# A change to a kernel

A Trainium2 kernel in Tile for eight cores. Each change is traced through the code before it is run; then its result is given, and at the end why.

## The inputs

From the reference program:

~~~python
D_MODEL = 1024
BATCH = 1
SEQ = 256
DEPTH = 1
SSM_GROUP = 16
N_SSM_GROUPS = 32
SSM_WIDTH = SSM_GROUP * N_SSM_GROUPS
SSM_STATE = 64
DT_MIN = 0.001
DT_MAX = 0.1
N_HEADS = 8
HEAD_DIM = 64
ATTN_WIDTH = N_HEADS * HEAD_DIM
MOBA_BLOCK = 256
MOBA_TOPK = 3
Q_CHUNK = 128
ROPE_THETA = 10000.0
D_FF = 2816
RMS_EPS = 1e-6
NEG_INF = -1e30
IN_WIDTH = SSM_WIDTH + 3 * ATTN_WIDTH + 2 * D_MODEL
kernel_name = "hybrid_s5_moba_macaron_block"
_drawn_inputs = setup_float32
def setup_float32(seed: int = 0) -> dict:
    key = jax.random.key(0)
    ks = iter(jax.random.split(key, 40))
    def nrm(shape, scale):
        return jax.random.normal(next(ks), shape, jnp.float32) * scale
    def gain(shape):
        return 1.0 + nrm(shape, 0.01)
    G, P, Hg = N_SSM_GROUPS, SSM_STATE, SSM_GROUP
    a_im_base = jnp.pi * jnp.arange(P, dtype=jnp.float32)
    return {
        "x": nrm((BATCH, SEQ, D_MODEL), 1.0),
        "ffn1_norm": gain((DEPTH, D_MODEL)),
        "ffn1_w_gate": nrm((DEPTH, D_MODEL, D_FF), D_MODEL ** -0.5),
        "ffn1_w_up": nrm((DEPTH, D_MODEL, D_FF), D_MODEL ** -0.5),
        "ffn1_w_down": nrm((DEPTH, D_FF, D_MODEL), D_FF ** -0.5),
        "mix_norm": gain((DEPTH, D_MODEL)),
        "w_in": nrm((DEPTH, D_MODEL, IN_WIDTH), D_MODEL ** -0.5),
        "ssm_a_re": -0.5 + nrm((DEPTH, G, P), 0.01),
        "ssm_a_im": a_im_base + nrm((DEPTH, G, P), 0.01),
        "ssm_b_re": nrm((DEPTH, G, P, Hg), (2.0 * Hg) ** -0.5),
        "ssm_b_im": nrm((DEPTH, G, P, Hg), (2.0 * Hg) ** -0.5),
        "ssm_c_re": nrm((DEPTH, G, Hg, P), (2.0 * P) ** -0.5),
        "ssm_c_im": nrm((DEPTH, G, Hg, P), (2.0 * P) ** -0.5),
        "ssm_d": nrm((DEPTH, SSM_WIDTH), 1.0),
        "ssm_log_dt": jax.random.uniform(next(ks), (DEPTH, G), jnp.float32, math.log(DT_MIN), math.log(DT_MAX)),
        "glu_w": nrm((DEPTH, SSM_WIDTH, SSM_WIDTH), SSM_WIDTH ** -0.5),
        "glu_b": nrm((DEPTH, SSM_WIDTH), 0.01),
        "w_branch_ssm": nrm((DEPTH, SSM_WIDTH, D_MODEL), SSM_WIDTH ** -0.5),
        "w_branch_attn": nrm((DEPTH, ATTN_WIDTH, D_MODEL), ATTN_WIDTH ** -0.5),
        "w_out": nrm((DEPTH, D_MODEL, D_MODEL), D_MODEL ** -0.5),
        "ffn2_norm": gain((DEPTH, D_MODEL)),
        "ffn2_w_gate": nrm((DEPTH, D_MODEL, D_FF), D_MODEL ** -0.5),
        "ffn2_w_up": nrm((DEPTH, D_MODEL, D_FF), D_MODEL ** -0.5),
        "ffn2_w_down": nrm((DEPTH, D_FF, D_MODEL), D_FF ** -0.5),
        "final_norm": gain((D_MODEL,)),
    }
def setup_float32(seed=0):
    import zlib
    import numpy as np
    out = dict(_drawn_inputs(seed))
    spreads = {}
    factors = {'ffn1_norm': 8.0,
     'mix_norm': 8.0,
     'ssm_a_re': 64.0,
     'ssm_a_im': 41.36,
     'ssm_b_re': 60.816,
     'ssm_b_im': 59.384,
     'ssm_c_re': 59.76,
     'ssm_c_im': 59.6,
     'ssm_log_dt': 43.208,
     'glu_b': 200.0,
     'ffn2_norm': 199.436,
     'final_norm': 184.773}
    for name, (base, spread) in spreads.items():
        noise = np.random.default_rng([zlib.crc32(name.encode()), seed]).standard_normal(out[name].shape)
        drawn = base * np.exp(spread * noise) if base else spread * noise
        out[name] = __import__('jax').numpy.asarray(drawn.astype(out[name].dtype))
    for name, factor in factors.items():
        out[name] = (out[name] * factor).astype(out[name].dtype)
    return out
def setup_inputs():
    return {k: jnp.asarray(v).astype(jnp.bfloat16) for k, v in setup_float32(0).items()}
~~~

## The kernel

This version passes the check below.

~~~python
import math
import ml_dtypes
import numpy as np
import concourse.bass as bass
import concourse.tile as tile
from concourse import mybir
from concourse.libnrt import PhysicalAddress, logical_to_physical_core_id
from concourse.replica_groups import get_dma_mask_from_physical
_N_CORES = 8
ALL = ("core_a", "core_b", "hbm")
BF = mybir.dt.bfloat16
F32 = mybir.dt.float32
AF = mybir.ActivationFunctionType
OP = mybir.AluOpType
AX = mybir.AxisListType
D = 1024
T = 256
KT = 8
FF = 352
NJ = 22
TC = 4
NB = T // TC
EPS = 1e-6
NEG = -1e30
MAGIC = 12582912.0
TWO_PI = 6.2831849
def input_shard_spec():
    col = (None, None, ALL)
    return {
        "ffn1_w_gate": col,
        "ffn1_w_up": col,
        "ffn1_w_down": col,
        "ffn2_w_gate": col,
        "ffn2_w_up": col,
        "ffn2_w_down": col,
        "mix_norm": (None, ALL),
        "ffn2_norm": (None, ALL),
        "final_norm": (ALL,),
        "ssm_a_re": (None, ALL, None),
        "ssm_a_im": (None, ALL, None),
        "ssm_b_re": (None, ALL, None, None),
        "ssm_b_im": (None, ALL, None, None),
        "ssm_c_re": (None, ALL, None, None),
        "ssm_c_im": (None, ALL, None, None),
        "ssm_d": (None, ALL),
        "ssm_log_dt": (None, ALL),
        "w_branch_ssm": col,
        "w_branch_attn": col,
        "w_out": col,
    }
def _rope_tables():
    d = np.arange(32, dtype=np.float64)
    inv = (10000.0 ** (-(2.0 * d) / 64.0)).astype(np.float32)
    pos = np.arange(T, dtype=np.float32)
    ang = (inv[:, None] * pos[None, :]).astype(np.float32)
    c = np.cos(ang)
    s = np.sin(ang)
    cos = np.concatenate([c, c, c, c], 0)
    sin = np.concatenate([-s, s, -s, s], 0)
    cos[:64] *= 0.125
    sin[:64] *= 0.125
    return np.ascontiguousarray(np.concatenate([cos, sin], 1).astype(ml_dtypes.bfloat16))
def kernel(tc, ins, outs):
    nc = tc.nc
    out = outs[0]
    V, S, G, PE, SP = nc.vector, nc.scalar, nc.gpsimd, nc.tensor, nc.sync
    groups = [list(range(8))]
    NK = TC + 1
    with (
        tc.sbuf_pool(name="c", bufs=1) as sb,
        tc.psum_pool(name="ps", bufs=1) as pp,
        tc.manual_schedule(),
    ):
        def sbt(shape, dt, name):
            return sb.tile(shape, dt, name=name)
        def bank(shape, dt, name):
            return pp.tile(shape, dt, name=name, tag="bank", bufs=6)
        def accb(shape, dt, name):
            return pp.tile(shape, dt, name=name, tag="acc", bufs=2)
        def tt(o, a, b, op, e=None):
            return (e or V).tensor_tensor(out=o, in0=a, in1=b, op=op)
        def ts(o, a, s1, op0, s2=None, op1=None, e=None):
            if op1 is None:
                return (e or V).tensor_scalar(out=o, in0=a, scalar1=s1, scalar2=None, op0=op0)
            return (e or V).tensor_scalar(out=o, in0=a, scalar1=s1, scalar2=s2, op0=op0, op1=op1)
        def mm(o, l, r, st, sp):
            return PE.matmul(o, lhsT=l, rhs=r, start=st, stop=sp)
        def after(dma, inst):
            tc.add_manual_dep(dma.ins, inst.ins.name, mybir.DependencyInfo(mybir.DependencyClass.Sync, mybir.DependencyReason.DATA), reason="load order")
        ones = sbt([128, 256], BF, "ones")
        identf = sbt([128, 128], F32, "identf")
        onesf = sbt([128, 128], F32, "onesf")
        ident = sbt([128, 128], BF, "ident")
        ident2f = sbt([128, 128], F32, "ident2f")
        ident4f = sbt([128, 128], F32, "ident4f")
        ident2 = sbt([128, 128], BF, "ident2")
        mask = sbt([128, 128], BF, "mask")
        epsc = sbt([128, 1], F32, "epsc")
        onec = sbt([128, 1], F32, "onec")
        scr = sbt([128, 16], F32, "scr")
        a_in = sbt([128, 2, 2], BF, "a_in")
        b_in = sbt([128, 2, 2, 16], BF, "b_in")
        c_in = sbt([64, 2, 2, 64], BF, "c_in")
        ldt = sbt([128, 2], BF, "ldt")
        d_in = sbt([128, 1], BF, "d_in")
        glub = sbt([128, 4], BF, "glub")
        g1 = sbt([128, KT], BF, "g1")
        gains = sbt([128, 2], BF, "gains")
        fgb = sbt([128, 128], BF, "fgb")
        x_sb = sbt([128, 2, D], BF, "x_sb")
        xo_sb = sbt([128, 2, 128], BF, "xo_sb")
        wg = [sbt([128, KT, FF], BF, f"wg{i}") for i in range(2)]
        wu = [sbt([128, KT, FF], BF, f"wu{i}") for i in range(2)]
        wd = [sbt([128, 11, 256], BF, f"wd{i}") for i in range(2)]
        win = sbt([128, KT, 4, 64], BF, "win")
        wga = sbt([128, KT, 2, 128], BF, "wga")
        glw = sbt([128, 4, 512], BF, "glw")
        wbs = sbt([128, 4, 128], BF, "wbs")
        wba = sbt([128, 4, 128], BF, "wba")
        wo = sbt([128, KT, 128], BF, "wo")
        rope = sbt([128, 2, T], BF, "rope")
        rope_d = nc.inline_tensor(_rope_tables(), name="rope_tab")
        Z = sbt([128, 2, TC, 2, 4, 16], BF, "Z")
        Gk = sbt([128, 2, 2, NK, 4, 16], BF, "Gk")
        sc = sbt([128, 2, 2, NB], F32, "sc")
        scz = sbt([128, 2, 2, NB], F32, "scz")
        SS = sbt([128, 2, 2, NB], BF, "SS")
        kk = sbt([128, NB], F32, "kk")
        kki = sbt([128, NB], mybir.dt.int32, "kki")
        hall = [sbt([128, 11, 2, T], BF, f"hall{i}") for i in range(2)]
        xg1 = sbt([128, KT, T], BF, "xg1")
        ssa_ = sbt([128, T], BF, "ssa")
        ssa = ssa_[0:8]
        yall = sbt([128, 4, T], BF, "yall")
        oall = sbt([128, 4, T], BF, "oall")
        mall = sbt([128, KT, T], BF, "mall")
        xg2 = sbt([128, KT, T], BF, "xg2")
        ssb_ = sbt([128, T], BF, "ssb")
        ssb = ssb_[0:8]
        xf = [sbt([128, KT, 128], BF, f"xf{h}") for h in range(2)]
        sf = [sbt([128, KT], F32, f"sf{h}") for h in range(2)]
        shared = [hall[0], hall[1], xg1, ssa_, yall, oall, mall, xg2, ssb_, xf[0], xf[1], sf[0], sf[1]]
        vw = ins["w_in"][0].rearrange("(p j) c -> p j c", j=KT)
        def load_w(i, nm, a, n):
            src = ins[f"ffn{i+1}_w_{nm}"][0].rearrange("(p j) c -> p j c", j=KT)
            return SP.dma_start(out=(wg if nm == "gate" else wu)[i][:, a:a + n], in_=src[:, a:a + n])
        def load_d(i, Rs=range(8), eng=None):
            vd = ins[f"ffn{i+1}_w_down"][0].rearrange("(R j q e) c -> R q j (e c)", R=8, j=11, q=16)
            return [(eng or SP).dma_start(out=wd[i][16 * R:16 * R + 16], in_=vd[R]) for R in Rs]
        def load_win(s):
            return SP.dma_start(out=win[:, :, (0, 2, 3, 1)[s], :], in_=vw[:, :, bass.ds(pid * 64 + 512 * s, 64)])
        def load_wga(s):
            return SP.dma_start(out=wga[:, :, s, :], in_=vw[:, :, bass.ds(pid * 128 + 2048 + 1024 * s, 128)])
        SP.dma_start(out=x_sb[:, 0, :], in_=ins["x"][0, 0:128, :])
        SP.dma_start(out=x_sb[:, 1, :], in_=ins["x"][0, 128:256, :])
        for a, n in ((0, 1), (1, 1), (2, 2), (4, 2), (6, 2)):
            load_w(0, "gate", a, n)
        for a in range(0, KT, 4):
            load_w(0, "up", a, 4)
        pid = SP.partition_id()
        vx = ins["x"][0].rearrange("(h p) d -> p h d", h=2)
        SP.dma_start(out=xo_sb[:], in_=vx[:, :, bass.ds(pid * 128, 128)])
        load_d(0)
        SP.dma_start(out=rope[:], in_=rope_d[:, :].rearrange("p (s t) -> p s t", s=2))
        for ci_, nm in enumerate(("re", "im")):
            SP.dma_start(out=b_in[:, ci_], in_=ins["ssm_b_" + nm][0].rearrange("a b h -> (a b) h").rearrange("(r q) h -> q r h", r=2))
        V.memset(ones[:], 1.0)
        V.memset(epsc[:], EPS)
        V.memset(onec[:], 1.0)
        V.memset(d_in[:], 0.0)
        G.memset(onesf[:], 1.0)
        G.affine_select(out=identf[:], in_=onesf[:], pattern=[[1, 128]], compare_op=OP.is_equal, fill=0.0, base=0, channel_multiplier=-1)
        G.dma_start(out=g1[:], in_=ins["ffn1_norm"][0].rearrange("(p j) -> p j", j=KT))
        vl = ins["ssm_log_dt"][0].rearrange("(r g) -> g r", g=2)
        for g in range(2):
            (G if g == 0 else S).dma_start(out=ldt[g * 64:(g + 1) * 64, :], in_=vl[g:g + 1, :].broadcast_to([64, 2]))
        for ci_, nm in enumerate(("re", "im")):
            (G if ci_ == 0 else S).dma_start(out=a_in[:, ci_, :], in_=ins["ssm_a_" + nm][0].rearrange("a b -> (a b)").rearrange("(r q) -> q r", r=2))
        nscr = [0]
        def warm_act(func, dep):
            i = nscr[0]
            nscr[0] += 1
            n = dep.shape[0]
            S.activation(out=scr[0:n, i:i + 1], in_=dep, func=func, scale=0.0, bias=onec[0:n, 0:1])
        def warm_pe(n, cols=256, dep=None):
            pw = bank([128, 256], F32, f"pw{nscr[0]}")
            nscr[0] += 1
            for i in range(n):
                mm(pw[:, 0:cols], ones[:, 0:128], (dep if dep is not None else ones[:])[:, 0:cols], True, True)
        V.memset(mask[:], 0.0)
        V.memset(scz[:], 1.0)
        V.memset(scz[:, :, :, 0:1], 0.0)
        V.memset(SS[:, :, :, 0:1], 0.0)
        G.iota(kki[:], pattern=[[1, NB]], base=0, channel_multiplier=0)
        G.affine_select(out=mask[:], in_=mask[:], pattern=[[-1, 128]], compare_op=OP.is_ge, fill=NEG, base=0, channel_multiplier=1)
        G.dma_start(out=gains[:, 0:1], in_=ins["mix_norm"][0].rearrange("(p o) -> p o", o=1))
        G.dma_start(out=d_in[0:64], in_=ins["ssm_d"][0].rearrange("(p o) -> p o", o=1))
        V.memset(Z[:], 0.0)
        V.memset(Gk[:], 0.0)
        V.tensor_copy(out=ident[:], in_=identf[:])
        ts(ident2[:], identf[:], 2.0, OP.mult)
        V.tensor_copy(out=kk[:], in_=kki[:])
        V.memset(ssa_[:].bitcast(F32), 0.0)
        V.memset(ssb_[:].bitcast(F32), 0.0)
        v_sb = sbt([128, 2, 128], BF, "v_sb")
        qr = sbt([128, T], BF, "qr")
        kr = sbt([128, T], BF, "kr")
        V.memset(v_sb[:, :, 64:128], 0.0)
        V.memset(qr[64:128].bitcast(F32), 0.0)
        V.memset(kr[64:128].bitcast(F32), 0.0)
        warm_pe(11)
        NS = 30
        with tc.collective(replica_groups=groups, shared_outs=[t[:] for t in shared], sems=NS) as cc:
            sems = list(cc.sems)
            def bcast(dst, src, pattern, **sizes):
                s = sems.pop(0)
                inc = cc.remote_dma_broadcast_einops(dst, src, remote_sem=s, repeat=pattern, sizes=sizes)
                tr = cc.last_trigger
                cc.wait_inc(s, inc, acquire=[dst])
                return tr
            def spread(dst, src, q, j):
                return bcast(dst, src, "R (q j) f -> S (R q) j f", q=q, j=j)
            def rsq(o, i):
                S.activation(out=o, in_=i, func=AF.Abs_reciprocal_sqrt, scale=1.0 / D, bias=epsc[0:o.shape[0], 0:1])
            def t(name, shape, dt=F32):
                return sbt(shape, dt, "s_" + name)
            ar, ai = a_in[:, 0, :], a_in[:, 1, :]
            dt_, ard, th, rr, th4, den, tmp, tmq, nr = [t(n, [128, 2]) for n in "dt ard th rr th4 den tmp tmq nr".split()]
            frr, fi, fa, fb = [t(n, [128, 2]) for n in "frr fi fa fb".split()]
            mk = t("mk", [128, 2, NK])
            ang, ra, ck = t("ang", [128, 2, 2, NK]), t("ra", [128, 2, 2, NK]), t("ck", [128, 2, 2, NK])
            nck = t("nck", [128, 2, NK])
            bang, rb = t("bang", [128, 2, 2, NB]), t("rb", [128, 2, 2, NB])
            EF = t("EF", [128, 2, 2 * NB], BF)
            bb = t("bb", [128, 2, 2, 16])
            t1, t2 = t("t1", [128, 2, 2, 16]), t("t2", [128, 2, 2, 16])
            q1, q2 = t("q1", [128, 2, 2, TC, 16]), t("q2", [128, 2, 2, TC, 16])
            r1, r2 = t("r1", [128, 2, 2, NK, 16]), t("r2", [128, 2, 2, NK, 16])
            cT, cs = t("cT", [128, 2, 64]), t("cs", [128, 2, 2, 16])
            Kt = t("Kt", [64, TC + 1, 64], BF)
            V.memset(Kt[:, 0], 0.0)
            ZT = t("ZT", [64, 2, TC, 2, 128], BF)
            wsw = sbt([128, KT, 2, 2, 32], BF, "wsw")
            def kb(n):
                return kk[:, 0:n].unsqueeze(1).broadcast_to([128, 2, n])
            def b2(ap, n):
                return ap.unsqueeze(2).broadcast_to([128, 2, n])
            def setup_a():
                tt(th[:], ai, dt_[:], OP.mult, e=G)
                tt(den[:], ar, ar, OP.mult, e=G)
                ts(th[:], th[:], 1.0 / (2.0 * math.pi), OP.mult, e=G)
                tt(tmp[:], ai, ai, OP.mult, e=G)
                ts(rr[:], th[:], MAGIC, OP.add, MAGIC, OP.subtract, e=G)
                tt(den[:], den[:], tmp[:], OP.add, e=G)
                tt(th[:], th[:], rr[:], OP.subtract, e=G)
                pass
            def setup_b():
                tt(ang[:, 1], kb(NK), b2(th[:], NK), OP.mult, e=G)
                ts(th4[:], th[:], float(TC), OP.mult, e=G)
                ts(ang[:, 0], ang[:, 1], 0.25, OP.add, e=G)
                ts(rr[:], th4[:], MAGIC, OP.add, MAGIC, OP.subtract, e=G)
                ts(ra[:], ang[:], MAGIC, OP.add, MAGIC, OP.subtract, e=G)
                tt(th4[:], th4[:], rr[:], OP.subtract, e=G)
                tt(ang[:], ang[:], ra[:], OP.subtract, e=G)
            def setup_b2():
                tt(bang[:, 1], kb(NB), b2(th4[:], NB), OP.mult, e=G)
                ts(bang[:, 0], bang[:, 1], 0.25, OP.add, e=G)
            def setup_cb0():
                for c in range(2):
                    tt(ck[:, c], ck[:, c], mk[:], OP.mult)
                ts(nck[:], ck[:, 1], -1.0, OP.mult)
            def setup_cb():
                ni = ck[:, 1, :, 1]
                ts(gm[:, 0:1], gains[:, 0:1], 0.5, OP.mult)
                ts(nr[:], ck[:, 0, :, 1], 1.0, OP.subtract)
                tt(tmq[:], ni, ai, OP.mult)
                tt(fb[:], ni, ar, OP.mult)
                tt(fa[:], nr[:], ar, OP.mult)
                tt(tmp[:], nr[:], ai, OP.mult)
                tt(fa[:], fa[:], tmq[:], OP.add)
                tt(fb[:], fb[:], tmp[:], OP.subtract)
                tt(frr[:], fa[:], den[:], OP.mult)
                tt(fi[:], fb[:], den[:], OP.mult)
            def b3(ap2):
                return ap2.unsqueeze(2).broadcast_to([128, 2, 16])
            def bk(ap, n):
                return ap.unsqueeze(2).broadcast_to([128, 2, n, 16])
            def kc(ap, n):
                return ap.unsqueeze(3).broadcast_to([128, 2, n, 16])
            PL = [(0, 1, OP.subtract), (1, 0, OP.add)]
            def setup_d():
                for c, (p, q, op) in enumerate(PL):
                    tt(t1[:, c], b3(frr[:]), b_in[:, p], OP.mult)
                    tt(t2[:, c], b3(fi[:]), b_in[:, q], OP.mult)
                for c, (p, q, op) in enumerate(PL):
                    tt(bb[:, c], t1[:, c], t2[:, c], op)
                for c, (p, q, op) in enumerate(PL):
                    tt(q1[:, c], bk(bb[:, p], TC), kc(ck[:, 0, :, 0:TC], TC), OP.mult)
                    tt(q2[:, c], bk(bb[:, q], TC), kc(ck[:, 1, :, 0:TC], TC), OP.mult)
                setup_d2(0)
            def setup_d2(pr, cs_=(0, 1)):
                for c in cs_:
                    p, q, op = PL[c]
                    for hf in range(2):
                        sl = slice(hf * 64, hf * 64 + 64)
                        tt(Z[sl, pr, :, c, 2 * pr + hf, :], q1[sl, c, pr], q2[sl, c, pr], op)
            def setup_c1():
                pc = bank([128, 2, 64], BF, "pc")
                for c in range(2):
                    PE.transpose(pc[:, c, :], c_in[:, c].rearrange("p a b -> p (a b)"), ident[0:64, 0:64])
                for hf in range(2):
                    sl = slice(hf * 64, hf * 64 + 64)
                    pv_ = pc[:].rearrange("p c (r g h) -> p c r g h", r=2, g=2)
                    S.activation(out=cs[sl], in_=pv_[sl, :, :, hf, :], func=AF.Copy)
            def setup_e():
                g0 = None
                for c in range(2):
                    i = tt(r1[:, c], bk(cs[:, 0], NK), kc(ck[:, 0] if c == 0 else nck[:], NK), OP.mult, e=G)
                    g0 = g0 or i
                    tt(r2[:, c], bk(cs[:, 1], NK), kc(ck[:, 1 - c], NK), OP.mult, e=G)
                return g0
            def setup_f(c, e, hfs=range(2)):
                for hf in hfs:
                    sl = slice(hf * 64, hf * 64 + 64)
                    for pr in range(2):
                        tt(Gk[sl, pr, c, :, 2 * pr + hf, :], r1[sl, c, pr], r2[sl, c, pr], OP.subtract, e=e)
            def setup_z(pr):
                pz = bank([128, TC, 128], BF, f"pz{pr}")
                for k in range(TC):
                    PE.transpose(pz[:, k, :], Z[:, pr, k].rearrange("p c a b -> p (c a b)"), ident[:])
                for c in range(2):
                    V.tensor_copy(out=ZT[:, pr, :, c], in_=pz[64 * c:64 * c + 64])
            def setup_k():
                pk = bank([128, TC, 64], F32, "pk")
                for c in range(2):
                    for pr in range(2):
                        zf = Z[:, pr].rearrange("p k c a b -> p (k c a b)")[:, 64 * c:64 * c + 128]
                        mm(pk[:], zf, Gk[:, pr, c, 0:TC].rearrange("p k a b -> p k (a b)"), c + pr == 0, c + pr == 2)
                    if c == 0:
                        mm(pk[:, 0], dI[:], ident[:, 0:64], False, False)
                return pk
            xT = sbt([128, KT, T], BF, "xT")
            ss0 = sbt([128, 2], F32, "ss0")
            junk = sbt([128, D], BF, "junk")
            junk2 = sbt([128, D], BF, "junk2")
            g1f = sbt([128, KT], F32, "g1f")
            gm = sbt([128, 2], F32, "gm")
            V.tensor_copy(out=g1f[:], in_=g1[:])
            dg = sbt([128, 2, 128], F32, "dg")
            perm = sbt([128, 128], BF, "perm")
            inv0 = sbt([128, T], F32, "inv0")
            xoT = sbt([128, T], BF, "xoT")
            S.activation(out=junk[:], in_=x_sb[:, 0, :], func=AF.Square, accum_out=ss0[:, 0:1])
            S.activation(out=dt_[:], in_=ldt[:], func=AF.Exp)
            S.activation(out=junk[:], in_=x_sb[:, 1, :], func=AF.Square, accum_out=ss0[:, 1:2])
            pts = []
            for h in range(2):
                pt = bank([128, KT, 128], BF, f"pt{h}")
                pts.append(pt)
                xv = x_sb[:, h, :].rearrange("p (c j) -> p j c", j=KT)
                for j in range(KT):
                    PE.transpose(pt[:, j, :], xv[:, j, :], ident[:])
            def evac(h, a, n):
                hs = slice(h * 128, (h + 1) * 128)
                tt(xT[:, a:a + n, hs], pts[h][:, a:a + n, :], g1f[:, a:a + n].unsqueeze(2).broadcast_to([128, n, 128]), OP.mult)
            evac(0, 0, 2)
            tt(ard[:], ar, dt_[:], OP.mult)
            tt(mk[:], kb(NK), b2(ard[:], NK), OP.mult)
            S.activation(out=mk[:], in_=mk[:], func=AF.Exp)
            setup_a()
            setup_b()
            setup_b2()
            for b_ in range(4):
                G.tensor_copy(out=perm[:, 32 * b_:32 * b_ + 32], in_=ident[:, 32 * (b_ ^ 1):32 * (b_ ^ 1) + 32])
            for ci_, nm in enumerate(("re", "im")):
                vc = ins["ssm_c_" + nm][0].rearrange("g h p -> (g h) p")
                G.dma_start(out=c_in[:, ci_], in_=vc.unsqueeze(1).broadcast_to([64, 2, 64]))
            for h in range(2):
                G.memset(xf[h][:], 1.0)
                G.memset(sf[h][:], 1.0)
            evac(1, 0, 2)
            evac(0, 2, 3)
            evac(1, 2, 3)
            evac(0, 5, 3)
            rsq(ss0[:], ss0[:])
            for j in range(5, 8):
                S.activation(out=xT[:, j, 128:256], in_=pts[1][:, j, :], func=AF.Copy, scale=g1f[:, j:j + 1])
            warm_act(AF.Silu, ss0[:, 0:1])
            for h in range(2):
                ts(dg[:, h], identf[:], ss0[:, h:h + 1], OP.mult)
            pinv = accb([128, T], F32, "pinv")
            def inv0_step():
                for h in range(2):
                    mm(pinv[:, h * 128:(h + 1) * 128], onesf[:], dg[:, h], True, True)
                V.tensor_copy(out=inv0[:], in_=pinv[:])
            M = [128, 128, 96]
            hl = [None]
            def ffn(i, xin, inv, gorder, hooks):
                if i == 0:
                    pg = [bank([128, T], F32, f"pg{i}{q}") for q in range(3)]
                    pu_ = [bank([128, T], F32, f"pu{i}{q}") for q in range(3)]
                else:
                    pgu = [bank([128, T], F32, f"p{'gu'[w]}{i}{q}") for q in range(3) for w in range(2)]
                    pg, pu_ = pgu[0::2], pgu[1::2]
                HV = ((0, 128), (128, 128))
                gs, us = [[sbt([128, T], BF if i == 1 else F32, f"{n}{i}{q}") for q in range(3)] for n in ("gs", "us")]
                gf = [sbt([128, T], F32, f"gf{i}{q}") for q in range(3)]
                hh = [sbt([128, T], BF, f"hh{i}{q}") for q in range(3)]
                def part(W, P_, q, k0, k1, a=0, n=T):
                    m = M[q]
                    for k in range(k0, k1):
                        mm(P_[q][0:m, a:a + n], W[:, k, 128 * q:128 * q + m], xin[:, k, a:a + n], k == 0, k == KT - 1)
                def f_g(q):
                    m = M[q]
                    tt(gf[q][0:m], pg[q][0:m], inv[0:m], OP.mult)
                    S.activation(out=gs[q][0:m], in_=gf[q][0:m], func=AF.Silu)
                def f_u(q):
                    m = M[q]
                    tt(us[q][0:m], gs[q][0:m], (invb if i == 1 else inv)[0:m], OP.mult)
                def send_h(q, a, n):
                    jj = M[q] // 32
                    tot = 0
                    s_h = None
                    for e in range(2):
                        if e == 0 or q > 0:
                            s_h = sems.pop(0)
                            tot = 0
                        tot += cc.remote_dma_broadcast_einops(hall[i][:, 4 * q:4 * q + jj, e, a:a + n], hh[q][e:M[q]:2, a:a + n], remote_sem=s_h,
                                                              repeat="R (j q) f -> S (R q) j f", sizes=dict(q=16, j=jj))
                        if q > 0:
                            cc.wait_inc(s_h, tot, acquire=[hall[i][:, 4 * q:4 * q + jj, e, a:a + n]])
                    if q == 0:
                        cc.wait_inc(s_h, tot, acquire=[hall[i][:, 4 * q:4 * q + jj, :, a:a + n]])
                def f_h(q, halves=((0, T),)):
                    m = M[q]
                    for a, n in halves:
                        hl[0] = tt(hh[q][0:m, a:a + n], us[q][0:m, a:a + n], pu_[q][0:m, a:a + n], OP.mult)
                        send_h(q, a, n)
                if gorder is None:
                    part(wg[i], pg, 0, 0, 8, 0, 128)
                    part(wu[i], pu_, 0, 0, 8, 0, 128)
                    hooks[0]()
                    part(wg[i], pg, 0, 0, 8, 128, 128)
                    part(wu[i], pu_, 0, 0, 8, 128, 128)
                    f_g(0)
                    tt(us[0][:], pu_[0][:], inv[:], OP.mult)
                    V.tensor_copy(out=invb[:], in_=inv[:])
                    tt(hh[0][:], gs[0][:], us[0][:], OP.mult)
                    send_h(0, 0, T)
                    part(wg[i], pg, 1, 0, 8)
                    f_g(1)
                    part(wu[i], pu_, 1, 0, 8)
                    tt(us[1][:], pu_[1][:], inv[:], OP.mult)
                    tt(hh[1][:], gs[1][:], us[1][:], OP.mult)
                    send_h(1, 0, T)
                    part(wg[i], pg, 2, 0, 8)
                    for h in range(2):
                        tt(gf[2][0:96, HS[h]], pg[2][0:96, HS[h]], inv[0:96, HS[h]], OP.mult)
                        S.activation(out=gs[2][0:96, HS[h]], in_=gf[2][0:96, HS[h]], func=AF.Silu)
                    part(wu[i], pu_, 2, 0, 8)
                    for h in range(2):
                        tt(us[2][0:96, HS[h]], gs[2][0:96, HS[h]], invb[0:96, HS[h]], OP.mult)
                    for h in range(2):
                        tt(hh[2][0:96, HS[h]], us[2][0:96, HS[h]], pu_[2][0:96, HS[h]], OP.mult)
                    send_h(2, 0, T)
                else:
                    for n, (w, q, k0, k1) in enumerate(gorder):
                        part((wg, wu)[w][i], (pg, pu_)[w], q, k0, k1)
                        if n in hooks:
                            hooks[n]()
                    f_g(0)
                    S.activation(out=ck[:], in_=ang[:], func=AF.Sin, scale=TWO_PI)
                    f_g(1)
                    V.reciprocal(den[:], den[:])
                    f_u(0)
                    f_h(0)
                    f_g(2)
                    setup_cb0()
                    f_u(1)
                    ts(rb[:], bang[:], MAGIC, OP.add, MAGIC, OP.subtract)
                    f_h(1)
                    tt(bang[:], bang[:], rb[:], OP.subtract, e=G)
                    f_u(2)
                    setup_cb()
                    f_h(2)
                return hl[0]
            HS = (slice(0, 128), slice(128, 256))
            def emit_x(pd, scale, gcol, dst, ssdst, name, mid=None, warm=0, hook=None, xs_in=None):
                pay = sbt([128, T], BF, name + "pay")
                sq = sbt([128, T], BF, name + "sq")
                xs = xs_in if xs_in is not None else sbt([128, T], F32, name + "xs")
                sqis = []
                def pay_sq(h):
                    ts(pay[:, HS[h]], pd[h][:], gm[:, gcol:gcol + 1], OP.mult)
                    sqis.append(S.activation(out=sq[:, HS[h]], in_=pd[h][:], func=AF.Square, scale=scale))
                    spread(dst[:, :, HS[h]], pay[:, HS[h]], 16, 8)
                ssr = sbt([1, T], BF, name + "ssr")
                ssi = []
                def ss_part(sl):
                    pss = bank([128, sl.stop - sl.start], F32, f"{name}pss{sl.start}")
                    mm(pss[:], ones[:, 0:128], sq[:, sl], True, True)
                    if mid:
                        ssi.append(sqis[1])
                        S.activation(out=ssr[:, sl], in_=pss[0:1], func=AF.Copy)
                    else:
                        ssi.append(V.tensor_copy(out=ssr[:, sl], in_=pss[0:1]))
                def ss_send(sl):
                    bcast(ssdst[:, sl], ssr[:, sl], "R o f -> S (R o) f")
                def xs_copy(h):
                    S.activation(out=xs[:, HS[h]], in_=pd[h][:], func=AF.Copy, scale=scale)
                if mid:
                    pre, post = mid
                    pay_sq(0)
                    pay_sq(1)
                    pre()
                    ss_part(slice(0, T))
                    ss_send(slice(0, T))
                    xs_copy(0)
                    xs_copy(1)
                    post()
                else:
                    pay_sq(0)
                    xs_copy(0)
                    pay_sq(1)
                    xs_copy(1)
                    warm_pe(warm, 128, pay[:])
                    ss_part(HS[0])
                    hook(0)
                    ss_send(HS[0])
                    ss_part(HS[1])
                    ss_send(HS[1])
                return xs, ssi[-1]
            gord = [(0, q, k0, k1) for k0, k1 in ((0, 1), (1, 2), (2, 4), (4, 5)) for q in range(3)]
            gord += [(0, 0, 5, 8), (0, 1, 5, 8), (1, 0, 0, 4), (0, 2, 5, 7), (1, 0, 4, 8), (0, 2, 7, 8), (1, 1, 0, 8), (1, 2, 0, 8)]
            hlast = ffn(0, xT, inv0, gord, {11: inv0_step})
            setup_c1()
            po = bank([128, T], BF, "po")
            for h in range(2):
                PE.transpose(po[:, h * 128:(h + 1) * 128], xo_sb[:, h, :], ident[:])
            S.activation(out=xoT[:], in_=po[:], func=AF.Copy)
            S.activation(out=EF[:], in_=bang[:].rearrange("p a b c -> p a (b c)"), func=AF.Sin, scale=TWO_PI)
            setup_e()
            L = load_win(0)
            after(L, hlast)
            load_win(3)
            setup_d()
            setup_d2(1, (0,))
            setup_f(0, G)
            df = sbt([128, 1], F32, "df")
            S.activation(out=df[:], in_=d_in[:], func=AF.Copy)
            dI = sbt([128, 128], BF, "dI")
            S.activation(out=dI[:], in_=identf[:], func=AF.Copy, scale=df[:, 0:1])
            warm_act(AF.Abs_reciprocal_sqrt, df[:, 0:1])
            pd1 = [accb([128, 128], F32, f"pd1{h}") for h in range(2)]
            def down1(h, cs_):
                for c in cs_:
                    mm(pd1[h][:], wd[0][:, c // 2, (c % 2) * 128:(c % 2) * 128 + 128], hall[0][:, c // 2, c % 2, HS[h]], c == 0, c == NJ - 1)
            warm_pe(2)
            down1(0, range(8))
            down1(1, range(8))
            for h in range(2):
                mm(pd1[h][:], ident2[:], xoT[:, HS[h]], False, False)
            for cs_ in (range(8, 16, 2), range(9, 16, 2), (16, 18, 20), (17, 19, 21)):
                for h in range(2):
                    down1(h, cs_)
            pks = []
            def x1_pre():
                setup_d2(1, (1,))
                setup_f(1, V, (0,))
                setup_f(1, G, (1,))
                setup_z(0)
            def x1_post():
                setup_z(1)
                pks.append(setup_k())
                tt(sc[:], scz[:], mk[:, :, TC:TC + 1].unsqueeze(1).broadcast_to([128, 2, 2, NB]), OP.mult, e=G)
                ts(ident4f[:], identf[:], 4.0, OP.mult, e=G)
            x1s, tr1 = emit_x(pd1, 0.5, 0, xg1, ssa, "x1", (x1_pre, x1_post))
            L = load_win(1)
            after(L, tr1)
            load_win(2)
            load_wga(0)
            SP.dma_start(out=glub[:], in_=ins["glu_b"][0].rearrange("(p j) -> p j", j=4))
            SP.dma_start(out=glw[:], in_=ins["glu_w"][0].rearrange("(p j) c -> p j c", j=4))
            load_wga(1)
            SP.dma_start(out=gains[:, 1:2], in_=ins["ffn2_norm"][0].rearrange("(p o) -> p o", o=1))
            SP.dma_start(out=wbs[:], in_=ins["w_branch_ssm"][0].rearrange("(p j) c -> p j c", j=4))
            SP.dma_start(out=wba[:], in_=ins["w_branch_attn"][0].rearrange("(p j) c -> p j c", j=4))
            pgt = [accb([128, T], F32, f"pgt{w}") for w in range(2)]
            gt = sbt([128, 2, T], F32, "gt")
            sg = sbt([128, 2, T], BF, "sg")
            def gates(w, k0=0, k1=KT):
                for k in range(k0, k1):
                    mm(pgt[w][:], wga[:, k, w, :], xg1[:, k, :], k == 0, k == KT - 1)
            pu = bank([128, T], F32, "pu")
            pinv1 = bank([128, T], F32, "inv1p")
            inv1 = sbt([128, T], F32, "inv1")
            uv_sb = sbt([128, NB, TC], BF, "uv_sb")
            uv2 = uv_sb[:].rearrange("p a b -> p (a b)")
            u_sb = uv_sb[0:64]
            def pu_mm(h, k0, k1):
                for k in range(k0, k1):
                    mm(pu[:, HS[h]], win[:, k, 0:2, :], xg1[:, k, HS[h]], k == 0, k == KT - 1)
            pu_mm(0, 0, 8)
            warm_pe(1)
            mm(pinv1[:], ones[:, 0:128], ssa_[:], True, True)
            rsq(inv1[:], pinv1[:])
            pu_mm(1, 0, 8)
            tt(uv2, pu[:], inv1[:], OP.mult)
            S.activation(out=Kt[:, 1:TC + 1], in_=pks[0][0:64], func=AF.Copy)
            warm_act(AF.Gelu_apprx_tanh, inv1[:, 0:1])
            pV = bank([128, 2, 2, NB], F32, "pV")
            for pr in range(2):
                for c in range(2):
                    for s_ in range(TC):
                        mm(pV[:, c, pr, :], ZT[:, pr, TC - 1 - s_, c, :], u_sb[:, :, s_], s_ == 0, s_ == TC - 1)
            py = bank([128, TC, NB], F32, "py")
            for tI in range(TC):
                for s_ in range(tI + 1):
                    mm(py[:, tI, :], Kt[:, tI - s_:tI - s_ + 2, :].rearrange("p k a -> p (k a)"), u_sb[:, :, s_], tI == 0 and s_ == 0, False)
            pv = bank([128, 2, 64], BF, "pv")
            for h in range(2):
                PE.transpose(pv[:, h, :], uv_sb[64:128].rearrange("p a b -> p (a b)")[:, HS[h]], ident[64:128, 64:128])
            q_sb = sbt([128, T], BF, "q_sb")
            pqk = bank([128, T], F32, "pqk")
            for k in range(KT):
                mm(pqk[:], win[:, k, 2:4, :], xg1[:, k, :], k == 0, k == KT - 1)
            S.activation(out=q_sb[:], in_=pqk[:], func=AF.Copy)
            pqs = bank([128, T], F32, "pqs")
            gates(0, 0, 4)
            mm(pqs[:], perm[:], q_sb[:], True, True)
            gates(0, 4)
            VE = sbt([128, 2, 2 * NB], BF, "VE")
            VF = sbt([128, 2, 2 * NB], BF, "VF")
            pVv = pV[:].rearrange("p c r j -> p c (r j)")
            def bc2(ap):
                return ap.unsqueeze(1).broadcast_to([128, 2, 2 * NB])
            tt(VE[:], pVv, bc2(EF[:, 0]), OP.mult)
            tt(VF[:], pVv, bc2(EF[:, 1]), OP.mult)
            W_ = sbt([128, 2, 2 * NB], BF, "W_")
            tt(W_[:, 0], VE[:, 0], VF[:, 1], OP.add)
            tt(W_[:, 1], VE[:, 1], VF[:, 0], OP.subtract)
            z_ = sbt([128, 2, 2 * NB], BF, "z_")
            V.tensor_tensor_scan(out=z_[:].rearrange("p a b -> p (a b)"), data0=sc[:].rearrange("p a b c -> p (a b c)"),
                                 data1=W_[:].rearrange("p a b -> p (a b)"), initial=0.0, op0=OP.mult, op1=OP.add)
            qa = sbt([128, T], BF, "qa")
            qb = sbt([128, T], BF, "qb")
            rn = sbt([128, 2, T], BF, "rn")
            for s_ in range(2):
                tt(rn[:, s_], rope[:, s_], inv1[:], OP.mult, e=G)
            tt(qa[:], q_sb[:], rn[:, 0], OP.mult, e=G)
            ts(ident2f[:], identf[:], 2.0, OP.mult, e=G)
            ZE = sbt([128, 2, 2 * NB], BF, "ZE")
            ZF = sbt([128, 2, 2 * NB], BF, "ZF")
            tt(ZE[:], z_[:], bc2(EF[:, 0]), OP.mult)
            tt(ZF[:], z_[:], bc2(EF[:, 1]), OP.mult)
            zr = lambda Z_, c: Z_[:, c].rearrange("p (r j) -> p r j", r=2)[:, :, 0:NB - 1]
            tt(SS[:, 0, :, 1:NB], zr(ZE, 0), zr(ZF, 1), OP.subtract)
            tt(SS[:, 1, :, 1:NB], zr(ZF, 0), zr(ZE, 1), OP.add)
            tt(qb[:], pqs[:], rn[:, 1], OP.mult)
            tt(kr[0:64], qa[64:128], qb[64:128], OP.add)
            tt(qr[0:64], qa[0:64], qb[0:64], OP.add)
            V.tensor_copy(out=v_sb[:, :, 0:64], in_=pv[:])
            glubh = sbt([128, 4], F32, "glubh")
            ts(glubh[:], glub[:], 0.5, OP.mult)
            for tI in range(TC):
                for pr in range(2):
                    for c in range(2):
                        mm(py[:, tI, :], Gk[:, pr, c, tI:tI + 2].rearrange("p k a b -> p (k a b)"), SS[:, c, pr, :], False, tI == TC - 1 and pr == 1 and c == 1)
            y_sb = sbt([64, NB, TC], BF, "y_sb")
            gy = S.activation(out=y_sb[:], in_=py[64:128].rearrange("p a b -> p b a"), func=AF.Gelu_apprx_tanh)
            try_ = spread(yall[:], y_sb[:].rearrange("p a b -> p (a b)"), 16, 4)
            L = SP.dma_start(out=wo[:], in_=ins["w_out"][0].rearrange("(p j) c -> p j c", j=KT))
            after(L, gy)
            load_w(1, "gate", 0, 4)
            load_w(1, "gate", 4, 2)
            load_w(1, "gate", 6, 2)
            gates(1, 0, 3)
            P = sbt([128, 2, T], BF, "P")
            nmx = sbt([128, 2], F32, "nmx")
            sm = sbt([128, 2], F32, "sm")
            pSs = [bank([128, T], F32, f"pS{h}") for h in range(2)]
            mm(pSs[0][:, 0:128], qr[:, 0:128], kr[:, 0:128], True, False)
            mm(pSs[0][:, 0:128], ident[:], mask[:], False, True)
            mm(pSs[1][:, 0:128], qr[:, 128:256], kr[:, 0:128], True, True)
            mm(pSs[1][:, 128:256], qr[:, 128:256], kr[:, 128:256], True, False)
            mm(pSs[1][:, 128:256], ident[:], mask[:], False, True)
            gates(1, 3)
            for h in range(2):
                nk = 128 * (h + 1)
                V.tensor_reduce(out=nmx[:, h:h + 1], in_=pSs[h][:, 0:nk], axis=AX.X, op=OP.max, negate=True)
                S.activation(out=P[:, h, 0:nk], in_=pSs[h][:, 0:nk], func=AF.Exp, bias=nmx[:, h:h + 1], accum_out=sm[:, h:h + 1])
            yg = sbt([128, 4, T], BF, "yg")
            tz = sbt([128, 4, T], BF, "tz")
            pzs = []
            def glu_mm(j2, j0=0, j1=4):
                if j0 == 0:
                    pzs.append(bank([128, T], F32, f"pzz{j2}"))
                for j in range(j0, j1):
                    mm(pzs[j2][:], glw[:, j, :].rearrange("p (q c) -> p c q", c=4)[:, j2, :], yall[:, j, :], j == 0, j == 3)
            def tz_(j2):
                S.activation(out=tz[:, j2], in_=pzs[j2][:], func=AF.Tanh, bias=glubh[:, j2:j2 + 1], scale=0.5)
            def yg_(j2):
                return V.scalar_tensor_tensor(out=yg[:, j2], in0=tz[:, j2], scalar=1.0, in1=yall[:, j2], op0=OP.add, op1=OP.mult)
            pT = bank([128, 2, T], BF, "pT")
            PT = sbt([128, 2, T], BF, "PT")
            def nrm(h):
                nk = 128 * (h + 1)
                V.reciprocal(sm[:, h:h + 1], sm[:, h:h + 1])
                ts(P[:, h, 0:nk], P[:, h, 0:nk], sm[:, h:h + 1], OP.mult)
            def trp(h):
                for kt in range(h + 1):
                    PE.transpose(pT[:, kt, HS[h]], P[:, h, kt * 128:(kt + 1) * 128], ident[:])
            po_ = [bank([128, 128], F32, f"po_{h}") for h in range(2)]
            o_sb = sbt([64, T], BF, "o_sb")
            for w in range(2):
                tt(gt[:, w], pgt[w][:], inv1[:], OP.mult)
            nrm(0)
            nrm(1)
            glu_mm(0)
            tz_(0)
            S.activation(out=sg[:, 0], in_=gt[:, 0], func=AF.Tanh, scale=0.5)
            trp(0)
            glu_mm(1)
            tz_(1)
            S.activation(out=sg[:, 1], in_=gt[:, 1], func=AF.Tanh, scale=0.5)
            V.tensor_copy(out=PT[:, 0, HS[0]], in_=pT[:, 0, HS[0]])
            trp(1)
            mm(po_[0][:], v_sb[:, 0], PT[:, 0, HS[0]], True, True)
            gpt = V.tensor_copy(out=PT[:, :, HS[1]], in_=pT[:, :, HS[1]])
            go = ts(o_sb[:, HS[0]], po_[0][0:64], 2.0, OP.mult)
            spread(oall[:, :, HS[0]], o_sb[:, HS[0]], 16, 4)
            glu_mm(2)
            mm(po_[1][:], v_sb[:, 0], PT[:, 0, HS[1]], True, False)
            mm(po_[1][:], v_sb[:, 1], PT[:, 1, HS[1]], False, True)
            go = yg_(0)
            ts(o_sb[:, HS[1]], po_[1][0:64], 2.0, OP.mult)
            spread(oall[:, :, HS[1]], o_sb[:, HS[1]], 16, 4)
            after(load_w(1, "up", 0, 4), go)
            tz_(2)
            yg_(1)
            glu_mm(3)
            for h in range(2):
                S.activation(out=tz[:, 3, HS[h]], in_=pzs[3][:, HS[h]], func=AF.Tanh, bias=glubh[:, 3:4], scale=0.5)
            yg_(2)
            px2 = [accb([128, 128], F32, f"px2{h}") for h in range(2)]
            pa = [bank([128, 128], F32, f"pa{h}") for h in range(2)]
            pb = [bank([128, 128], F32, f"pb{h}") for h in range(2)]
            m1 = sbt([128, T], BF, "m1")
            m2 = sbt([128, T], BF, "m2")
            mg = sbt([128, T], BF, "mg")
            def yg3(h):
                V.scalar_tensor_tensor(out=yg[:, 3, HS[h]], in0=tz[:, 3, HS[h]], scalar=1.0, in1=yall[:, 3, HS[h]], op0=OP.add, op1=OP.mult)
            def pb_mm(h):
                for j in range(4):
                    mm(pb[h][:], wba[:, j, :], oall[:, j, HS[h]], j == 0, j == 3)
            def merge(h):
                V.scalar_tensor_tensor(out=m1[:, HS[h]], in0=sg[:, 0, HS[h]], scalar=1.0, in1=pa[h][:], op0=OP.add, op1=OP.mult)
                V.scalar_tensor_tensor(out=m2[:, HS[h]], in0=sg[:, 1, HS[h]], scalar=1.0, in1=pb[h][:], op0=OP.add, op1=OP.mult)
                r_ = tt(mg[:, HS[h]], m1[:, HS[h]], m2[:, HS[h]], OP.add)
                spread(mall[:, :, HS[h]], mg[:, HS[h]], 16, 8)
                return r_
            yg3(0)
            yg3(1)
            for j in range(3):
                for h in range(2):
                    mm(pa[h][:], wbs[:, j, :], yg[:, j, HS[h]], j == 0, False)
            mm(pa[0][:], wbs[:, 3, :], yg[:, 3, HS[0]], False, True)
            pb_mm(0)
            merge(0)
            warm_act(AF.Abs_reciprocal_sqrt, sg[:, 1, 0:1])
            mm(pa[1][:], wbs[:, 3, :], yg[:, 3, HS[1]], False, True)
            pb_mm(1)
            for h in range(2):
                mm(px2[h][:], ident4f[:], x1s[:, HS[h]], True, False)
            tmg = merge(1)
            after(load_w(1, "up", 4, 2), tmg)
            load_w(1, "up", 6, 2)
            warm_pe(9, 128, dep=mg[:, HS[0]])
            for h in range(2):
                for k in range(KT):
                    mm(px2[h][:], wo[:, k, :], mall[:, k, HS[h]], False, k == KT - 1)
            ts(gm[:, 1:2], gains[:, 1:2], 0.25, OP.mult)
            x2s = sbt([128, T], F32, "x2xs")
            pd2 = [accb([128, 128], F32, f"pd2{h}") for h in range(2)]
            x2hi = sbt([128, 128], BF, "x2hi")
            x2lo = sbt([128, 128], BF, "x2lo")
            def pd2_split():
                V.tensor_copy(out=x2hi[:], in_=x2s[:, HS[1]])
                tt(x2lo[:], x2s[:, HS[1]], x2hi[:], OP.subtract)
            def pd2_res(h):
                if h == 1:
                    mm(pd2[1][:], x2hi[:], ident2[:], False, False)
                    mm(pd2[1][:], x2lo[:], ident2[:], False, False)
                    return
                mm(pd2[h][:], x2s[:, HS[h]], ident2f[:], h == 0, False)
            _, tr2 = emit_x(px2, 0.25, 1, xg2, ssb, "x2", None, 2, pd2_res, x2s)
            pd2_split()
            L = load_d(1)[0]
            after(L, tr2)
            SP.dma_start(out=fgb[:], in_=ins["final_norm"].rearrange("(o p) -> o p", o=1).broadcast_to([128, 128]))
            def inv2_step():
                for h in range(2):
                    mm(p2[h][:], ones[:, 0:128], ssb_[:, HS[h]], True, True)
                    rsq(inv2t[:, HS[h]], p2[h][:])
            p2 = [bank([128, 128], F32, f"inv2p{h}") for h in range(2)]
            inv2t = sbt([128, T], F32, "inv2")
            invb = sbt([128, T], BF, "inv2b")
            ffn(1, xg2, inv2t, None, {0: inv2_step})
            def down2(h, cs_):
                for c in cs_:
                    mm(pd2[h][:], hall[1][:, c // 2, c % 2, HS[h]], wd[1][:, c // 2, (c % 2) * 128:(c % 2) * 128 + 128], h == 1 and c == 0, c == NJ - 1)
            warm_act(AF.Abs_reciprocal_sqrt, inv2t[:, 0:1])
            for cs_ in (range(8), range(8, 16, 2), range(9, 16, 2), (16, 18, 20), (17, 19, 21)):
                for h in range(2):
                    down2(h, cs_)
                if cs_[0] == 8:
                    pd2_res(1)
            pay = sbt([128, T], BF, "x3pay")
            ssl = sbt([128, 2], F32, "ssl")
            sq3 = sbt([128, 128], F32, "x3sq")
            for h in range(2):
                S.activation(out=sq3[:], in_=pd2[h][:], func=AF.Square, scale=0.5, accum_out=ssl[:, h:h + 1])
                V.scalar_tensor_tensor(out=pay[:, HS[h]], in0=pd2[h][:], scalar=0.5, in1=fgb[:], op0=OP.mult, op1=OP.mult)
            fsem = [sems.pop(0) for _ in range(4)]
            for arm in tc.SwitchCoreId([mybir.EngineType.Pool], n=512):
                r = arm.logical % _N_CORES
                first = arm.logical - r
                node = arm.node_id_4
                phys = [logical_to_physical_core_id(first + k, node) for k in range(_N_CORES)]
                dst = PhysicalAddress.from_phys(phys[0], node_id=node)
                masks = [get_dma_mask_from_physical(p_, dst.phys) for p_ in phys]
                total = sum(m.bit_count() for m in masks)
                parts = [(a_, b_) for h in range(2) for a_, b_ in ((sf[h][:, r:r + 1], ssl[:, h:h + 1]), (xf[h][:, r], pay[:, HS[h]]))]
                for k, (a_, b_) in enumerate(parts):
                    cc.remote_dma(a_, b_, remote_sem=fsem[k], pid=dst.pnc, routing_id=dst.rid, dma_engine_mask=masks[r])
                if r == 0:
                    for k in range(4):
                        cc.wait_inc(fsem[k], total, acquire=[(sf, xf)[k % 2][k // 2][:]])
            ss3 = sbt([128, 2], F32, "ss3")
            inv3 = sbt([128, 2], F32, "inv3")
            of = sbt([128, 2, KT, 128], BF, "of")
            for h in range(2):
                S.activation(out=sq3[:, 0:KT], in_=sf[h][:], func=AF.Copy, accum_out=ss3[:, h:h + 1])
                rsq(inv3[:, h:h + 1], ss3[:, h:h + 1])
            for h, cuts in ((0, (0, 4, 8)), (1, (0, 4, 8))):
                for a, b, eng in zip(cuts, cuts[1:], (SP, SP)):
                    ts(of[:, h, a:b], xf[h][:, a:b], inv3[:, h:h + 1], OP.mult)
                    eng.dma_start(out=out[0, HS[h], a * 128:b * 128], in_=of[:, h, a:b].rearrange("p a b -> p (a b)"))
            SP.clobber_nop([SP.lower_ap(t[:]) for t in (ssl, pay)])
            SP.keepalive_nop([SP.lower_ap(t[:]) for t in (hall[0], hall[1], xg1, ssa_, yall, oall, mall, xg2, ssb_, wd[1], wu[1], wg[1], sf[0], sf[1], xf[0], xf[1])])
~~~

## The check

Each version is built for the chip and then run in the instruction-level simulator with its race detector on. The run must end, and the outputs must be finite and agree with the reference within bounds. A version can fail by a data race, a semaphore race, a deadlock, NaN or inf, wrong values, a read of memory that it has not written, or a refusal by the build. The simulator fills memory that was never written with NaN and refuses most reads of bytes that still belong to an earlier tile. Tile gives a tile its slot at its first write; tiles of one tag take their slots in the order in which the code first writes them, while other ready work may be reordered; a deadlock over slots is found when the kernel is built. The race detector takes semaphore waits and drains, with what follows from them, as order. Queue order serves between TensorE's matmuls and transposes, except in the row-tile case below; on another engine it does not order a compute instruction's write after an earlier compute instruction's read, whatever the distance. It also counts as data races, when nothing orders them, two engines on one PSUM bank and 32-partition quadrant, reads included; two matmuls from different row tiles of one tiling mode into one bank and quadrant; and two Pool instructions in which different Q7 cores both read or both write the same 16 partitions, the cores being counted from each operand's start partition. A wait on an engine's compute instruction covers its earlier compute instructions. Most reads of SBUF or PSUM bytes last written under another tensor's name are refused, padding included.

## Change 1, to the kernel above

~~~diff
--- before.py
+++ after.py
@@ -674,7 +674,6 @@
             load_w(1, "gate", 0, 4)
             load_w(1, "gate", 4, 2)
             load_w(1, "gate", 6, 2)
-            gates(1, 0, 3)
             P = sbt([128, 2, T], BF, "P")
             nmx = sbt([128, 2], F32, "nmx")
             sm = sbt([128, 2], F32, "sm")
@@ -684,7 +683,7 @@
             mm(pSs[1][:, 0:128], qr[:, 128:256], kr[:, 0:128], True, True)
             mm(pSs[1][:, 128:256], qr[:, 128:256], kr[:, 128:256], True, False)
             mm(pSs[1][:, 128:256], ident[:], mask[:], False, True)
-            gates(1, 3)
+            gates(1)
             for h in range(2):
                 nk = 128 * (h + 1)
                 V.tensor_reduce(out=nmx[:, h:h + 1], in_=pSs[h][:, 0:nk], axis=AX.X, op=OP.max, negate=True)
@@ -712,8 +711,7 @@
                     PE.transpose(pT[:, kt, HS[h]], P[:, h, kt * 128:(kt + 1) * 128], ident[:])
             po_ = [bank([128, 128], F32, f"po_{h}") for h in range(2)]
             o_sb = sbt([64, T], BF, "o_sb")
-            for w in range(2):
-                tt(gt[:, w], pgt[w][:], inv1[:], OP.mult)
+            tt(gt[:, 0], pgt[0][:], inv1[:], OP.mult)
             nrm(0)
             nrm(1)
             glu_mm(0)
@@ -722,10 +720,11 @@
             trp(0)
             glu_mm(1)
             tz_(1)
-            S.activation(out=sg[:, 1], in_=gt[:, 1], func=AF.Tanh, scale=0.5)
             V.tensor_copy(out=PT[:, 0, HS[0]], in_=pT[:, 0, HS[0]])
             trp(1)
             mm(po_[0][:], v_sb[:, 0], PT[:, 0, HS[0]], True, True)
+            tt(gt[:, 1], pgt[1][:], inv1[:], OP.mult)
+            S.activation(out=sg[:, 1], in_=gt[:, 1], func=AF.Tanh, scale=0.5)
             gpt = V.tensor_copy(out=PT[:, :, HS[1]], in_=pT[:, :, HS[1]])
             go = ts(o_sb[:, HS[0]], po_[0][0:64], 2.0, OP.mult)
             spread(oall[:, :, HS[0]], o_sb[:, HS[0]], 16, 4)
~~~

### Trace

1. The hunks in order.
 - Hunk 1 removes `gates(1, 0, 3)`, three matmuls into `pgt[1]` (tag "acc") placed before the score matmuls.
 - Hunk 2 turns `gates(1, 3)` into `gates(1)`: k = 0..7 into `pgt[1]`, after the five `pSs` matmuls.
 - Hunk 3 replaces the loop over `w` by `tt(gt[:, 0], pgt[0][:], inv1[:], OP.mult)` alone.
 - Hunk 4 moves `tt(gt[:, 1], ...)` and the tanh into `sg[:, 1]` below the first `po_[0]` matmul. No shape, semaphore or DMA changes.

2. Accumulation flags of `pgt[1]`. `gates(w, k0=0, k1=KT)` issues `mm(pgt[w][:], wga[:, k, w, :], xg1[:, k, :], k == 0, k == KT - 1)`. With defaults, k=0 starts, k=3 is a middle one, k=7 stops. Before, 0..2 and 3..7 gave the same eight. Each product appears once and the start comes first; the sum is the same.

3. Does the "acc" rotation of two slots change? First writes in code order: `pinv`, `pd10`, `pd11`, `pgt0`, `pgt1`, `px20`, `px21`, `pd20`, `pd21`. `pgt1` is first written by `gates(1)` k=0, which now comes later, but still after `gates(0, 0, 4)` and before `px2` at `mm(px2[h][:], ident4f[:], ...)`. Order by tag is unchanged. `pgt1` takes the slot of `pd10` or `pd11`, whose readers (`xs_copy`, `pay_sq`) are far earlier.

4. Could `px2` now wait for a slot in a cycle? `px20` needs the release of `pgt0`, read by `gt[:, 0]`; `px21` that of `pgt1`, last read by the moved `gt[:, 1]`. That Vector op stands well before the first `px2` matmul, which follows `merge(0)`. Its inputs are `pgt[1]` (PE, before `glu_mm(0)`) and `inv1` (old). Nothing there depends on `px2`, so this wait resolves.

5. "bank" tag, six slots: is its order touched? Bank tiles here are `pSs0`, `pSs1`, then `pzz0`, `pT`, `pzz1`, `po_0`, `pzz2`, `po_1`, `pzz3`, `pa`, `pb`. The diff moves no write into any of them. The `pSs` matmuls issue three PE matmuls sooner, but need `qr`, `kr`, which depend on `qa`, `qb`, `pqs`; none of these reads `pgt[1]`. `pSs` slots need the release of older banks, such as `pqk`, `pV`, `pqs`, whose readers are Vector and Scalar ops above. `py` is released by the Gelu, already issued.

6. In-order engine cycle check, as `tc.manual_schedule()` suggests code order. Vector: after `yg`-free code come `gt[:, 0]`, `nrm(0)`, `nrm(1)`, copy of `PT[:, 0, HS[0]]`, `gt[:, 1]`, copy of `PT[:, :, HS[1]]`. The first copy needs `trp(0)` on PE, which needs `nrm(0)`: earlier. The `po_[0]` matmul needs that copy and comes after `trp(1)`. `gt[:, 1]` needs only PE work and `inv1`, both far above. The second copy needs `trp(1)`, also issued. Scalar: `tz_(0)`, `sg[:, 0]`, `tz_(1)`, `sg[:, 1]`, then `tz_(2)`. `sg[:, 1]` waits for `gt[:, 1]`, which waits for nothing on Scalar after `tz_(1)`. Every edge points backward.

7. Who reads `sg[:, 1]`? `merge(h)` reads `sg[:, 1, HS[h]]` and `warm_act(AF.Abs_reciprocal_sqrt, sg[:, 1, 0:1])` reads a column. Both stand after the moved tanh, so RAW edges are traced. `gt[:, 1]` is written once, immediately before its read. No uninitialised bytes.

8. Bank conflict between Vector on `pgt[1]` and PE? `gates(1)` ends with k=7 before `gt[:, 1]`; the "acc" tile has its own bank, and the next writer there is `px2`, through the release. Tile's tracking, which serialises same-bank pairs of engines within a tensor, covers the write-to-read edge. `pT` is read by the first copy while `trp(1)` writes columns 128:256 of the same bank: both instructions keep their former order, and that tracking serialises them too. The `pgt[0]` read waits for `gates(0, 4)`.

9. Does the moved work disturb DMA ordering? `go` is reassigned by `go = yg_(0)`, then `after(load_w(1, "up", 0, 4), go)`; both stand. `wga[:, :, 1]` was loaded by `load_wga(1)`, and `xg1` acquired earlier by `wait_inc`; the later matmuls read them while no writer remains. Weight loads of `wg[1]` touch another tensor.

10. Operand legality: `tt(gt[:, 1], pgt[1][:], inv1[:])` has one PSUM input and one SBUF input, fp32 output in SBUF, unchanged. The Trainium skill's PSUM page allows VectorE one PSUM tensor input. Tanh use on Scalar keeps its neighbours `tz_`, both Tanh, so values are unaffected.

11. Weighing: the change is a reordering with the same arithmetic. The riskiest new access is the late `gt[:, 1]` read of `pgt[1]` ahead of `px21` taking that slot; it is closed by its place before `merge(0)` and the first `px2` matmul, with the release gating that write. The forecast is that it passes.

Verdict before the run: it passes the check (chance of passing: 95 in 100).

### Result

The version passed the check.

## Why change 1 passed

A near version read memory that it had not written, or went out of bounds:

~~~text
concourse.bass_interp.WorkerFailure: Worker process crashed during simulation: 1 (exit code 1), 2 (exit code 1), 3 (exit code 1), 4 (exit code 1), 5 (exit code 1), 6 (exit code 1), 7 (exit code 1), 8 (exit code 1)
Worker 1 raised RuntimeError: Attempt to read data for sbuf tensor gt_596 (id: 122) accessed memory that's uninitialized
(The other workers' errors are in this exception's `raised`, and on stderr.)
~~~

From that version to this one:

~~~diff
--- before.py
+++ after.py
@@ -721,9 +721,9 @@
             glu_mm(1)
             tz_(1)
-            S.activation(out=sg[:, 1], in_=gt[:, 1], func=AF.Tanh, scale=0.5)
             V.tensor_copy(out=PT[:, 0, HS[0]], in_=pT[:, 0, HS[0]])
             trp(1)
             mm(po_[0][:], v_sb[:, 0], PT[:, 0, HS[0]], True, True)
             tt(gt[:, 1], pgt[1][:], inv1[:], OP.mult)
+            S.activation(out=sg[:, 1], in_=gt[:, 1], func=AF.Tanh, scale=0.5)
             gpt = V.tensor_copy(out=PT[:, :, HS[1]], in_=pT[:, :, HS[1]])
             go = ts(o_sb[:, HS[0]], po_[0][0:64], 2.0, OP.mult)
~~~

The place most easily broken is the pair that left its old position: the product into `gt[:, 1]` and the tanh that reads it. In this version the write `tt(gt[:, 1], pgt[1][:], inv1[:], OP.mult)` stands directly above `S.activation(out=sg[:, 1], in_=gt[:, 1], func=AF.Tanh, scale=0.5)`, so the traced read finds a writer and Tile makes ScalarE wait for VectorE.

Of that pair, the near version moved only the product. Its tanh stayed after `tz_(1)`, ahead of the product in code order. A dependency tracker that records accesses as they are written then sees a read with no earlier writer, so no wait for the product can be formed. Its run stopped with an uninitialized read of `gt_596`; the only lines that differ are the two positions of that tanh. The other read of `gt`, for `sg[:, 0]`, stands after its product in both versions, so the unwritten bytes are those of `gt[:, 1]`.

The rest holds by position. `gates(1)` issues k = 0 to 7 with the start at 0 and the stop at 7, and finishes before the product in code order. The product in turn precedes `mm(px2[h][:], ident4f[:], x1s[:, HS[h]], True, False)`, which reuses the "acc" slots, and the tanh precedes `warm_act` on `sg[:, 1, 0:1]` and both `merge` calls.

On a chip. No chip run of this version is shown, and a pass in the simulator leaves that open.

The trace in hindsight. The forecast was right. Step 7 decided it: "`gt[:, 1]` is written once, immediately before its read" is exactly what separates this version from the near one. Step 6 supports it, with the Vector and Scalar orders both pointing backward.

Step 5 gives a count and a list that can be checked. It says "The `pSs` matmuls issue three PE matmuls sooner"; that holds for the three of `gates(1, 0, 3)` and recounts as 3.
Its list puts `pzz0` after `pSs1`, `pT` between `pzz0` and `pzz1`, and `po_0` before `pzz2`, which matches the first writes, so the order stands. 

The result settles the doubt of step 4 about a slot cycle when the kernel is built, and those of step 6 about an engine cycle and of step 8 about a bank conflict in the simulator only.

To carry over. When a producer is moved down in a Tile kernel, check that each reader of its output moved below it too, since a read written ahead of its only writer gets no dependency on it; then check the slot's next owner.
